# A change to a kernel

A Trainium2 kernel in Tile. Each change is traced through the code before it is run; then its result is given, and at the end why.

## The inputs

From the reference program:

~~~python
D_MODEL = 2048
BATCH = 1
SEQ = 256
DEPTH = 2
PLE_DIM = 256
D_FF = 4 * D_MODEL
N_EVEN = (DEPTH + 1) // 2
N_ODD = DEPTH // 2
NORM_EPS = 1e-6
POOL_WINDOWS = (2, 4, 8, 16)
POOL_GROUP = D_MODEL // 16
POOL_WIDTH = POOL_GROUP * len(POOL_WINDOWS)
GLA_HEADS = 4
GLA_WIDTH = D_MODEL - POOL_WIDTH
GLA_DV = GLA_WIDTH // GLA_HEADS
GLA_DK = GLA_DV // 2
GLA_QK = GLA_HEADS * GLA_DK
GLA_GATE_RANK = 16
GLA_TAU = 16.0
GLA_CHUNK = 64
EVEN_SPLITS = (POOL_WIDTH, POOL_WIDTH + GLA_QK, POOL_WIDTH + 2 * GLA_QK,
               POOL_WIDTH + 2 * GLA_QK + GLA_WIDTH, POOL_WIDTH + 2 * GLA_QK + 2 * GLA_WIDTH)
EVEN_IN = POOL_WIDTH + 2 * GLA_QK + 2 * GLA_WIDTH + GLA_GATE_RANK
EVEN_MIX = POOL_WIDTH + GLA_WIDTH
RWKV_HEAD = 64
RWKV_WIDTH = D_MODEL // 2
RWKV_HEADS = RWKV_WIDTH // RWKV_HEAD
RWKV_DECAY_RANK = 64
RWKV_A_RANK = 64
RWKV_GATE_RANK = 160
RWKV_IN = 3 * RWKV_WIDTH + RWKV_DECAY_RANK + RWKV_A_RANK + RWKV_GATE_RANK
RWKV_LN_EPS = 64e-5
DIL_HEAD = 128
~~~

The reference program's inputs, by name, type and shape:

~~~text
x: float32 [1, 256, 2048]
p: float32 [2, 1, 256, 256]
norm_mix_pre: float32 [2, 2048]
norm_mix_post: float32 [2, 2048]
norm_ffn_pre: float32 [2, 2048]
norm_ffn_post: float32 [2, 2048]
ev_w_in: float32 [1, 2048, 5136]
ev_w_out: float32 [1, 2048, 2048]
pool_w: float32 [1, 4, 128, 128]
pool_scale: float32 [1, 512]
gla_gate_w2: float32 [1, 16, 768]
gla_gate_b: float32 [1, 768]
gla_norm: float32 [1, 384]
od_w_in: float32 [1, 2048, 6432]
od_w_out: float32 [1, 2048, 2048]
rwkv_mu: float32 [1, 3360]
rwkv_w0: float32 [1, 1024]
rwkv_w2: float32 [1, 64, 1024]
rwkv_a0: float32 [1, 1024]
rwkv_a2: float32 [1, 64, 1024]
rwkv_g2: float32 [1, 160, 1024]
rwkv_k_k: float32 [1, 1024]
rwkv_k_a: float32 [1, 1024]
rwkv_r_k: float32 [1, 16, 64]
rwkv_ln_w: float32 [1, 1024]
rwkv_ln_b: float32 [1, 1024]
ffn_up: float32 [2, 2048, 8192]
ffn_down: float32 [2, 8192, 2048]
ple_proj: float32 [2, 256, 2048]
ple_gate: float32 [2, 2048, 2048]
ple_norm: float32 [2, 2048]
~~~

## The kernel

This version passes the check below. Parts that the changes do not touch are left out, as marked.

~~~python
import math
from contextlib import ExitStack
import numpy as np
import concourse.bass as bass
import concourse.tile as tile
from concourse import mybir
F32 = mybir.dt.float32
F32R = mybir.dt.float32r
U8 = mybir.dt.uint8
AF = mybir.ActivationFunctionType
ALU = mybir.AluOpType
# ... lines 12 to 17 stand in the diff
FF = 8192
EPS = 1e-6
LN_EPS = 64e-5
KAPPA = math.exp(-0.5)
WINDOWS = (2, 4, 8, 16)
# ... lines 23 to 26 left out
for _name, _n in (("mix_pre", 32), ("ffn_pre", 32), ("ple", 32), ("pool_scale", 4), ("gate_b", 6),
                  ("mu_l", 3), ("mu_r", 8), ("mu_k", 8), ("mu_v", 8), ("w0", 8), ("a0", 8),
                  ("k_k", 8), ("k_a", 8), ("r_k", 8), ("ln_w", 8), ("ln_b", 8)):
# ... lines 30 to 33 left out
for _name, _n in (("ident", 128), ("band", 4 * 384), ("mask_g", 128), ("ones", 128), ("ones64", 128),
                  ("pick", 62), ("eye32", 1024), ("reset", 256), ("cos", 128), ("sin", 128), ("lnw", 384),
# ... lines 36 to 38 left out
def constants():
# ... lines 40 to 42 left out
    out["ident"] = np.eye(P, dtype=np.float32)
    band = np.zeros((P, 4, 384), np.float32)
    for g, w in enumerate(WINDOWS):
        full = np.zeros((S, S), np.float32)
        for tt in range(S):
# ... lines 48 to 53 left out
    same = (i[:, None] // 64) == (i[None, :] // 64)
# ... lines 55 to 59 left out
    out["eye32"] = np.broadcast_to(np.eye(32).reshape(1, -1), (P, 1024))
    out["ones"] = same.astype(np.float32)
    out["ones64"] = same.astype(np.float32) / 64
    out["reset"] = np.broadcast_to((t % 64 != 0).astype(np.float32), (P, S))
    inv = (10000.0 ** (-np.arange(64, dtype=np.float32) / np.float32(64))).astype(np.float32)
    ang = t.astype(np.float32)[:, None] * inv[None, :]
# ... lines 66 to 71 left out
    lnw = np.where(w > 0, np.log(np.maximum(w, 1)), -1e30).astype(np.float32)
    out["lnw"] = np.concatenate([lnw[:128, :128], lnw[128:]], 1)
    gla = np.zeros((P, 8, P))
    for n, m in enumerate(LEVELS):
        blk = (i[:, None] // (2 * m)) == (i[None, :] // (2 * m))
        gla[:, n] = blk & (i[:, None] % (2 * m) < m) & (i[None, :] % (2 * m) >= m)
# ... lines 78 to 83 stand in the diff
        self.parts, self.taps = parts, taps or {}
        pool = lambda name, bufs, **kw: ctx.enter_context(tc.tile_pool(name=name, bufs=bufs, **kw))
        self.const = pool("const", 1)
        self.keep = pool("keep", 1)
        self.wr, self.wh, self.wl = pool("wr", 4), pool("wh", 3), pool("wl", 3)
        self.tp = pool("tp", 18)
        self.acc = pool("acc", ACB, space=PSUM)
        self.mp = pool("mp", MPB, space=PSUM)
        self.dl = pool("dl", DLB, space=PSUM)
        self.small = pool("small", 3)
        self.junk = pool("junk", 2)
        self.rbp = pool("rbp", 1)
        nc = self.nc
        self.vec = self.const.tile([P, NVEC], F32, name="vec")
        nc.sync.dma_start(out=self.vec, in_=a["vec"])
        self.ident = self.const.tile([P, P], F32, name="ident")
        nc.sync.dma_start(out=self.ident, in_=self.cst("ident"))
        self.one = self.const.tile([P, P], F32, name="one")
        nc.vector.memset(self.one, 1.0)
        self.eps = self.const.tile([P, 2], F32, name="eps")
        nc.vector.memset(self.eps[:, 0:1], EPS)
        nc.vector.memset(self.eps[:, 1:2], LN_EPS)
        self.x = [[self.keep.tile([P, 512], F32, name=f"x{tt}{c}") for c in range(4)] for tt in range(2)]
        self.ls = None
        self.load_x(0)
        self.pre = None
        if parts is None or parts[0] != "even":
            for c in range(1, 4):
                self.load_x(c)
    def load_x(self, c):
        for tt in range(2):
            self.nc.sync.dma_start(out=self.x[tt][c], in_=self.a["x"][tt * P:(tt + 1) * P, c * 512:(c + 1) * 512])
    def layer(self, i):
        if self.ls is not None:
# ... lines 118 to 120 left out
        lp = self.ls.enter_context(self.tc.tile_pool(name=f"ls{i}", bufs=1))
# ... lines 122 to 124 left out
        for k in range(2):
            ps = self.mp.tile([P, 512], F32, name="mp")
            for tt in range(2):
                nc.tensor.transpose(ps[:, tt * P:(tt + 1) * P], pin[:, tt, k * P:(k + 1) * P], self.ident)
# ... lines 129 to 140 left out
    def mask(self, out, name):
        n = CST[name][1]
        raw = self.wr.tile([P, 1024], F32, name="raw")
        self.nc.sync.dma_start(out=raw[:, :n], in_=self.cst(name))
        self.nc.vector.tensor_copy(out=out.rearrange("p l i -> p (l i)"), in_=raw[:, :n])
    def v(self, name, i):
        o, n = VECS[name]
        assert i < n
        return self.vec[:, o + i:o + i + 1]
# ... lines 150 to 152 left out
    def load(self, src):
        nc = self.nc
        _, a, n = src.shape
        raw = self.wr.tile([P, 1024], F32, name="raw")
        hi = self.wh.tile([P, 1024], F32R, name="hi")
# ... lines 158 to 160 left out
        nc.scalar.copy(out=hi[:, :w], in_=raw[:, :w])
        nc.vector.tensor_tensor(out=lo[:, :w], in0=raw[:, :w], in1=hi[:, :w].bitcast(F32), op=ALU.subtract)
        return (hi[:, :w].rearrange("p (a n) -> p a n", n=n), lo[:, :w].rearrange("p (a n) -> p a n", n=n))
    def split(self, ps, hi, lo, scale=None):
# ... lines 165 to 173 left out
        return (self.tp.tile([P, S], F32R, name="th"), self.tp.tile([P, S], F32R, name="tl"))
    def bform_g(self, w, xT, c0, n, sink, pre=()):
        nc = self.nc
        kts = len(xT)
        per = max(1, 1024 // n)
        ps = [self.acc.tile([P, 512], F32, name="acc") for _ in range(2)]
        k = 0
        while k < kts:
            a = min(per, kts - k)
            wh, wl = pre[k // per] if k // per < len(pre) else self.load_b(w, k, a, c0, n)
            for j in range(a):
                xh, xl = xT[k + j]
                first, last = k + j == 0, k + j == kts - 1
                for tt in range(2):
                    t = slice(tt * P, (tt + 1) * P)
                    nc.tensor.matmul(ps[tt][:, :n], xh[:, t], wh[:, j], start=first, stop=False)
                    nc.tensor.matmul(ps[tt][:, :n], xh[:, t], wl[:, j], start=False, stop=False)
                    nc.tensor.matmul(ps[tt][:, :n], xl[:, t], wh[:, j], start=False, stop=last)
                    if last:
                        sink(tt, ps[tt][:, :n])
                    yield 3 * n / 2400
            k += a
    def load_b(self, w, k, a, c0, n):
        return self.load(w[k * P:(k + a) * P, c0:c0 + n].rearrange("(a p) n -> p a n", p=P))
    def bform(self, *args, **kw):
        for _ in self.bform_g(*args, **kw):
            pass
    def aform_g(self, w, xT, c0, ps):
        nc = self.nc
        kts = len(xT)
        for k in range(0, kts, 8):
            wh, wl = self.load(w[k * P:(k + 8) * P, c0:c0 + P].rearrange("(a p) n -> p a n", p=P))
            for j in range(8):
                xh, xl = xT[k + j]
                nc.tensor.matmul(ps, wh[:, j], xh, start=k + j == 0, stop=False)
                nc.tensor.matmul(ps, wh[:, j], xl, start=False, stop=False)
                nc.tensor.matmul(ps, wl[:, j], xh, start=False, stop=k + j == kts - 1)
                yield 3 * S / 2400
    def aform(self, *args):
        for _ in self.aform_g(*args):
            pass
    def rstd(self, ssq, n, eps=0):
        nc = self.nc
        r = self.small.tile(list(ssq.shape), F32, name="rstd")
        nc.scalar.activation(out=r, in_=ssq, func=AF.Sqrt, bias=self.eps[:ssq.shape[0], eps:eps + 1], scale=1.0 / n)
        nc.vector.reciprocal(out=r, in_=r)
# ... lines 220 to 224 left out
            ps = self.mp.tile([P, 512], F32, name="mp")
# ... lines 226 to 266 left out
        xT = self.xT(lambda k: self.v("ffn_pre", i * KT + k))
# ... lines 268 to 286 left out
                    ps = self.acc.tile([P, 512], F32, name="acc")
# ... lines 288 to 318 left out
        xT = self.xT(lambda k: self.v("ple", i * KT + k))
# ... lines 320 to 338 left out
        ps = self.mp.tile([P, 512], F32, name="mp")
        for tt in range(2):
# ... lines 341 to 344 left out
        nc.scalar.copy(out=rb, in_=ps[:, :S])
        return r, rb
    def even(self):
        nc, tc, a = self.nc, self.tc, self.a
        H, DK, DV = 4, 192, 384
# ... lines 350 to 354 left out
        xT = self.xT(lambda k: self.v("mix_pre", k))
        with ExitStack() as st:
            cp = st.enter_context(tc.tile_pool(name="ev_c", bufs=1))
# ... lines 358 to 384 left out
            ps = self.mp.tile([P, 512], F32, name="mp")
# ... lines 386 to 391 left out
                ps = self.mp.tile([P, 512], F32, name="mp")
# ... lines 393 to 409 left out
                    ps = self.acc.tile([P, 512], F32, name="acc")
# ... lines 411 to 428 left out
            def scores(left, right, jt, it):
                ps = self.mp.tile([P, 512], F32, name="mp")
                for h in range(H):
                    for e, (lh, j) in enumerate(left[h]):
                        nc.tensor.matmul(ps[:, h * P:(h + 1) * P], lh[:, jt * P:(jt + 1) * P],
                                         right[:, j * S + it * P:j * S + (it + 1) * P], start=e == 0, stop=e == 1)
                return ps.rearrange("p (h i) -> p h i", i=P)
# ... lines 436 to 449 left out
            for n in range(8):
                lk, rq = (kT, qT) if n == 7 else (level(LEVELS[n]),) * 2
                lh = halves(lk, n)
# ... lines 453 to 463 left out
                ps = self.mp.tile([P, 512], F32, name="mp")
# ... lines 465 to 470 left out
                ps = self.mp.tile([P, 512], F32, name="mp")
# ... lines 472 to 475 left out
            for c in range(3):
                self.bform(w, xT, VV + 512 * c, 512,
                           lambda tt, ps: nc.scalar.mul(out=vv[tt][:, 512 * c:512 * (c + 1)], in_=ps,
                                                        mul=r[:, tt:tt + 1]))
# ... lines 480 to 482 left out
            for h in range(H):
                for tt in range(2):
                    ps = self.mp.tile([P, 512], F32, name="mp")
                    hs = slice(h * DV, (h + 1) * DV)
# ... lines 487 to 493 left out
                    ro = self.rstd(ssq, DV)
# ... lines 495 to 498 left out
            for h in range(H):
                hs = slice(h * DV, (h + 1) * DV)
                def sink(tt, ps):
# ... lines 502 to 510 left out
                    ps = self.mp.tile([P, 512], F32, name="mp")
# ... lines 512 to 517 left out
    def odd(self):
        nc, tc, a = self.nc, self.tc, self.a
        R0, K0, V0, L0, Q0 = 0, 1024, 2048, 3072, 3360
        w = a["od_w_in"]
        MU_R, MU_K, MU_V = 3, 11, 19
        xT = self.xT(lambda k: self.v("mix_pre", KT + k))
        rstd, rb = self.rows(self.x_ms())
        xs = nc.dram_tensor("x_spill", (8, P, 512), F32).ap()
        for tt in range(2):
            for c in range(4):
                nc.sync.dma_start(out=xs[4 * tt + c], in_=self.x[tt][c])
        co, dout = ([self.x[e][j // 2][:, (j % 2) * S:(j % 2 + 1) * S] for j in range(8)] for e in range(2))
        sc = nc.dram_tensor("rwkv_ops", (8, P, 5, S), F32).ap()
        ch = lambda t: t.rearrange("p (c t) -> p c t", t=64)
        mp = lambda: self.mp.tile([P, 512], F32, name="mp")
        H = [slice(64 * h, 64 * h + 64) for h in range(2)]
        mul = lambda o, x, y: nc.vector.tensor_tensor(out=o, in0=x, in1=y, op=ALU.mult)
        with ExitStack() as st:
            opened = lambda name, bufs, s=st: s.enter_context(tc.tile_pool(name=name, bufs=bufs))
            cp = opened("od_c", 1)
            zp = opened("od_z", 1)
# ... lines 539 to 542 left out
            mask = const(cp, "mask_g").rearrange("p (o t) -> p o t", o=2)
            ones, ones64 = const(cp, "ones"), const(cp, "ones64")
            L_all = cp.tile([P, 32, 64], F32, name="L_all")
            E_all = cp.tile([P, 32, 32], F32, name="E_all")
# ... lines 547 to 549 left out
            nc.vector.tensor_scalar(out=omu, in0=self.vec[:, m0:m0 + 27], scalar1=-1.0, scalar2=1.0,
                                    op0=ALU.mult, op1=ALU.add)
            o = VECS["k_a"][0]
            oka = cp.tile([P, 8], F32, name="oka")
            nc.vector.tensor_scalar(out=oka, in0=self.vec[:, o:o + 8], scalar1=-1.0, scalar2=1.0,
                                    op0=ALU.mult, op1=ALU.add)
            o = VECS["w0"][0]
            wa0 = cp.tile([P, 16], F32, name="wa0")
            nc.vector.tensor_scalar(out=wa0, in0=self.vec[:, o:o + 16], scalar1=0.5, scalar2=None, op0=ALU.mult)
            def shift(z, i, out):
                n = z.shape[0]
                nc.scalar.mul(out=out, in_=z, mul=omu[:n, i:i + 1])
                nc.vector.scalar_tensor_tensor(out=out[:, 1:], in0=z[:, :S - 1], scalar=self.vec[:n, m0 + i:m0 + i + 1],
# ... lines 563 to 575 stand in the diff
                pa = opened("od_a", 1, sa)
                p8 = opened("od_a8", 8, sa)
                p2 = opened("od_a2", 2, sa)
                reset = const(pa, "reset")
                pick = const(pa, "pick")
# ... lines 581 to 603 stand in the diff
                    nc.tensor.matmul(ps[:, S:512], w2a2[:, pc], la, start=True, stop=True)
                    cs = p2.tile([P, S], F32, name="cs")
                    sigmoid(cs, ps[:, :S], wa0[:, p:p + 1])
                    nc.vector.tensor_tensor_scan(out=cs, data0=reset, data1=cs, initial=0.0, op0=ALU.mult, op1=ALU.add)
                    nc.scalar.activation(out=e1s[p], in_=cs, func=AF.Exp, scale=-KAPPA)
# ... lines 609 to 633 stand in the diff
                                                   op0=ALU.mult, op1=ALU.mult)
                    nc.vector.scalar_tensor_tensor(out=ar[:, :, 0, 1:], in0=ch(kk)[:, :, 1:], scalar=-1.0,
                                                   in1=ch(e1)[:, :, :63], op0=ALU.mult, op1=ALU.mult)
                    nc.vector.tensor_scalar(out=ar[:, :, 0, 0], in0=ch(kk)[:, :, 0], scalar1=-1.0, scalar2=None,
                                            op0=ALU.mult)
                    mul(bv, kk, ra)
                    mul(bv, bv, e2)
                    nc.vector.tensor_scalar(out=ra, in0=ra, scalar1=self.v("k_a", p), scalar2=oka[:, p:p + 1],
# ... lines 642 to 662 stand in the diff
            nc.sync.dma_start(out=g2[:, 0], in_=a["rwkv_g2"][0:128, :])
# ... lines 664 to 692 stand in the diff
                Ab, Rb, Tb, Bb, Kb, Vb = BD[p % 2]
                e, m = EB[p % 2], MB[p % 2]
                ar = c2.tile([P, 4, 2, 64], F32, name="ar")
                nc.sync.dma_start(out=ar, in_=sc[p, :, 0:2].rearrange("p a b -> p (a b)")
                                  .rearrange("p (c o t) -> p c o t", o=2, t=64))
                four = lambda ap: ap.rearrange("p (c t) -> p c t", t=P)
                for h in H:
                    arv = sc[p, h, 0:2].rearrange("p a b -> p (a b)").rearrange("p (c o t) -> p c o t", o=2, t=64)
                    nc.sync.dma_start(out=Kb[h, :, h], in_=ch(sc[p, h, 4]))
                    nc.sync.dma_start(out=Bb[h, :, h], in_=ch(sc[p, h, 3]))
                    nc.sync.dma_start(out=Ab[h, :, h], in_=arv[:, :, 0])
# ... lines 704 to 745 stand in the diff
                    nc.tensor.matmul(px[:, :P], m[:, c, 0], T[:, 2, c], start=True, stop=state is None)
                    if state is not None:
# ... lines 748 to 766 stand in the diff
                            nc.vector.tensor_scalar(out=new, in0=pn, scalar1=dec, scalar2=None, op0=ALU.mult)
                        else:
                            nc.scalar.mul(out=state_d, in_=state, mul=dec)
# ... lines 770 to 787 stand in the diff
                nc.vector.tensor_tensor(out=y, in0=y, in1=t1, op=ALU.add)
# ... lines 789 to 794 stand in the diff
            for t in (cos, sin):
                for tt in range(2):
# ... lines 797 to 804 stand in the diff
                    o = d2.tile([P, 2, 2, 64], F32, name="ro")
                    t = d1.tile([P, 2, 2, 64], F32, name="rt")
                    mul(o[:, :, 0], pv[:, :, 0], cb)
                    mul(t[:, :, 0], pv[:, :, 1], sb)
                    mul(o[:, :, 1], pv[:, :, 1], cb)
# ... lines 810 to 826 stand in the diff
                    nc.tensor.matmul(ps[:, P:384], qT[:, h, P:S], kT[:, h], start=True, stop=True)
                    pr = d2.tile([P, 384], F32, name="pr")
                    nc.vector.tensor_tensor(out=pr, in0=ps[:, :384], in1=lnw, op=ALU.add)
                    mx = self.small.tile([P, 4], F32, name="mx")
                    parts = (slice(0, P), slice(P, 384))
                    for n, sl in enumerate(parts):
                        nc.vector.tensor_reduce(out=mx[:, n:n + 1], in_=pr[:, sl], axis=mybir.AxisListType.X,
                                                op=ALU.max, negate=True)
                        nc.scalar.activation(out=pr[:, sl], in_=pr[:, sl], func=AF.Exp, bias=mx[:, n:n + 1],
                                             accum_out=mx[:, 2 + n:3 + n])
                    nc.vector.reciprocal(out=mx[:, 2:4], in_=mx[:, 2:4])
# ... lines 838 to 858 stand in the diff
                self.split(co[p] if p < 8 else dout[p - 8], *mixT[p])
            for tt in range(2):
                for c in range(4):
                    nc.sync.dma_start(out=self.x[tt][c], in_=xs[4 * tt + c])
        self.out_proj(mixT, a["od_w_out"], 1)
    def out_proj(self, mixT, w, i):
        nc, tc = self.nc, self.tc
        self.layer(i)
        with tc.tile_pool(name=f"oy{i}", bufs=1) as yp:
            g = self.gains(yp, self.a["mix_post"][i:i + 1, :])
            y = [[yp.tile([P, 512], F32, name=f"y{tt}{c}") for c in range(4)] for tt in range(2)]
            part = self.small.tile([P, 2, 4], F32, name="ypart")
            for c in range(4):
                def sink(tt, ps):
                    self.note(part, tt, c, ps)
                    nc.vector.tensor_tensor(out=y[tt][c], in0=ps, in1=g[:, c * 512:(c + 1) * 512], op=ALU.mult)
                self.bform(w, mixT, c * 512, 512, sink)
            self.add_post(y, part)
    def run(self):
        parts = self.parts or ("even", "ffn0", "ple0", "odd", "ffn1", "ple1")
        for part in parts:
            if part[:-1] in ("ffn", "ple"):
                getattr(self, part[:-1])(int(part[-1]))
            else:
                getattr(self, part)()
            if "x_" + part in self.taps:
                for tt in range(2):
                    for c in range(4):
                        self.nc.sync.dma_start(out=self.taps["x_" + part][tt * P:(tt + 1) * P, c * 512:(c + 1) * 512],
                                               in_=self.x[tt][c])
_OUT = (1, S, D)
def arrays(inputs):
    g = {n: np.ascontiguousarray(np.asarray(v)) for n, v in inputs.items()}
    col = lambda v, n: np.ascontiguousarray(v.reshape(n, P).T)
# ... lines 893 to 914 left out
def build(nc, arrs, parts=None, taps=()):
# ... lines 916 to 919 left out
    tp = {n: nc.dram_tensor(f"tap_{n}", shape, F32, kind="ExternalOutput").ap() for n, shape in taps}
# ... lines 921 to 931 left out
~~~

## The check

Each version is built for the chip and then run in the instruction-level simulator with its race detector on. The run must end, and the outputs must be finite and agree with the reference within bounds. A version can fail by a data race, a semaphore race, a deadlock, NaN or inf, wrong values, a read of memory that it has not written, or a refusal by the build. The simulator fills memory that was never written with NaN and refuses most reads of bytes that still belong to an earlier tile. Tile gives a tile its slot at its first write; tiles of one tag take their slots in the order in which the code first writes them, while other ready work may be reordered; a deadlock over slots is found when the kernel is built.

## Change 1, to the kernel above

~~~diff
--- before.py
+++ after.py
@@ -12,6 +12,7 @@
 PSUM = bass.MemoryType.PSUM
 P = 128
 ACB, MPB, DLB = 3, 4, 1
+CW = 0.6
 S = 256
 D = 2048
 KT = D // P
@@ -78,6 +79,38 @@
     gla[:, 7] = np.eye(P)
     out["gla"] = gla
     return np.ascontiguousarray(np.concatenate([np.asarray(out[n], np.float32).reshape(P, -1) for n in CST], 1))
+class Drive:
+    def __init__(self):
+        self.t, self.chains, self.streams = 0.0, [], []
+    def chain(self, gen, wait=0.0, then=None):
+        self.chains.append([self.t + wait, gen, then])
+    def stream(self, gen, then=None):
+        self.streams.append((gen, then))
+    def run(self, until):
+        while not until():
+            for c in self.chains:
+                if c[0] <= self.t:
+                    break
+            else:
+                if not self.streams:
+                    self.t = min(c[0] for c in self.chains)
+                    continue
+                gen, then = self.streams[0]
+                try:
+                    self.t += next(gen)
+                except StopIteration:
+                    self.streams.pop(0)
+                    if then:
+                        then()
+                continue
+            try:
+                cost, wait = next(c[1])
+                self.t += cost
+                c[0] = self.t + wait
+            except StopIteration:
+                self.chains.remove(c)
+                if c[2]:
+                    c[2]()
 class Trunk:
     def __init__(self, ctx, tc, a, out, parts=None, taps=None):
         self.tc, self.nc, self.a, self.out = tc, tc.nc, a, out
@@ -563,13 +596,16 @@
                                                in1=out[:, 1:], op0=ALU.mult, op1=ALU.add)
             def project(c0, i, out):
                 ps = self.acc.tile([P, 512], F32, name="acc")
-                self.aform(w, xT, c0, ps[:, :S])
+                yield from self.aform_g(w, xT, c0, ps[:, :S])
                 z = zp.tile([P, S], F32, name="z")
                 mul(z, ps[:, :S], rb)
                 shift(z, i, out)
             def sigmoid(t, src, bias=0.0):
                 nc.scalar.activation(out=t, in_=src, func=AF.Tanh, scale=0.5, bias=bias)
                 nc.vector.tensor_scalar(out=t, in0=t, scalar1=0.5, scalar2=0.5, op0=ALU.mult, op1=ALU.add)
+            vs = dout
+            drive = Drive()
+            st.enter_context(tc.manual_schedule(engines={mybir.EngineType.PE}))
             lg, lh = (cp.tile([P, S], F32, name=n) for n in ("lg", "lh"))
             nc.gpsimd.memset(lh, 0.0)
             with ExitStack() as sa:
@@ -581,23 +617,30 @@
                 w2a2 = pa.tile([P, 1024], F32, name="w2a2")
                 nc.sync.dma_start(out=w2a2[0:64], in_=a["rwkv_w2"])
                 nc.sync.dma_start(out=w2a2[64:128], in_=a["rwkv_a2"])
+                p3 = opened("od_a3", 3, sa)
                 zl = pa.tile([P, 2, 288], F32, name="zl")
-                self.bform(w, xT, L0, 288, lambda tt, ps: nc.scalar.mul(out=zl[:, tt], in_=ps, mul=rstd[:, tt:tt + 1]))
                 lw, la, lz = (pa.tile([P, S], F32, name=n) for n in ("lw", "la", "lz"))
                 nc.gpsimd.memset(lw, 0.0)
                 nc.gpsimd.memset(la, 0.0)
-                for i, n in ((0, P), (1, P), (2, 32)):
-                    ps = mp()
-                    for tt in range(2):
-                        nc.tensor.transpose(ps[:n, tt * P:(tt + 1) * P], zl[:, tt, i * P:i * P + n], self.ident)
-                    shift(ps[:n, :S], i, (lz, lg, lh)[i][:n])
-                nc.scalar.activation(out=lw[0:64], in_=lz[0:64], func=AF.Tanh)
-                nc.vector.tensor_copy(out=la[64:128], in_=lz[64:128])
-                sigmoid(lg, lg)
-                sigmoid(lh[:32], lh[:32])
+                inv = pa.tile([P, S], F32, name="inv")
+                nc.gpsimd.memset(inv, 0.0)
+                bd = [pa.tile([P, 4, P], F32, name=f"bd{n}") for n in range(2)]
+                for t in bd:
+                    nc.gpsimd.memset(t, 0.0)
                 ks, e1s, e2s, rates = ([p8.tile([P, S], F32, name=n) for _ in range(8)] for n in ("k", "e1", "e2", "ra"))
-                pn = mp()
-                for p in range(8):
+                done = dict(low=False, norms=0, ops=0)
+                def low():
+                    for i, n in ((0, P), (1, P), (2, 32)):
+                        ps = mp()
+                        for tt in range(2):
+                            nc.tensor.transpose(ps[:n, tt * P:(tt + 1) * P], zl[:, tt, i * P:i * P + n], self.ident)
+                        shift(ps[:n, :S], i, (lz, lg, lh)[i][:n])
+                        yield 0.22, 0.0
+                    nc.scalar.activation(out=lw[0:64], in_=lz[0:64], func=AF.Tanh)
+                    nc.vector.tensor_copy(out=la[64:128], in_=lz[64:128])
+                    sigmoid(lg, lg)
+                    sigmoid(lh[:32], lh[:32])
+                def rate(p):
                     pc = slice(p * P, (p + 1) * P)
                     ps = mp()
                     nc.tensor.matmul(ps[:, 0:S], w2a2[:, pc], lw, start=True, stop=True)
@@ -609,25 +652,31 @@
                     nc.scalar.activation(out=e2s[p], in_=cs, func=AF.Exp, scale=KAPPA)
                     sigmoid(rates[p], ps[:, S:], wa0[:, 8 + p:9 + p])
                     nc.gpsimd.tensor_copy(out=decay[:, p], in_=ch(e1s[p])[:, :, 63])
-                    project(K0 + p * P, MU_K + p, ks[p])
+                    yield 0.87, 0.0
+                pn = mp()
+                def norm(p):
                     sq = p2.tile([P, S], F32, name="sq")
                     nc.scalar.activation(out=sq, in_=ks[p], func=AF.Square, scale=self.v("k_k", p))
+                    yield 0.0, 0.8
                     nc.tensor.matmul(pn[:32, :S], pick[:, 30 - 2 * p:62 - 2 * p], sq, start=p == 0, stop=p == 7)
-                inv = pa.tile([P, S], F32, name="inv")
-                nc.gpsimd.memset(inv, 0.0)
-                nc.scalar.activation(out=inv[:32], in_=pn[:32, :S], func=AF.Sqrt)
-                nc.vector.tensor_scalar(out=inv[:32], in0=inv[:32], scalar1=1e-12, scalar2=None, op0=ALU.max)
-                nc.vector.reciprocal(out=inv[:32], in_=inv[:32])
-                bd = [pa.tile([P, 4, P], F32, name=f"bd{n}") for n in range(2)]
-                for t in bd:
-                    nc.gpsimd.memset(t, 0.0)
-                for p in range(8):
-                    ps = mp()
+                    yield 0.43, 0.0
+                def normed():
+                    done["norms"] += 1
+                    if done["norms"] == 8:
+                        nc.scalar.activation(out=inv[:32], in_=pn[:32, :S], func=AF.Sqrt)
+                        nc.vector.tensor_scalar(out=inv[:32], in0=inv[:32], scalar1=1e-12, scalar2=None, op0=ALU.max)
+                        nc.vector.reciprocal(out=inv[:32], in_=inv[:32])
+                        for p in range(8):
+                            drive.chain(operands(p), 3.0 + 5 * p)
+                ops_ = [None] * 8
+                def operands(p):
                     sel = p2.tile([P, 2, 64], F32, name="sel")
                     nc.gpsimd.tensor_copy(out=sel, in_=self.ident[:, 2 * p:2 * p + 2, None].broadcast_to([P, 2, 64]))
+                    yield 0.0, 0.5
+                    ps = mp()
                     nc.tensor.matmul(ps[:, :S], sel.rearrange("p h d -> p (h d)"), inv, start=True, stop=True)
                     k, e1, e2, ra = ks[p], e1s[p], e2s[p], rates[p]
-                    op = p2.tile([P, 5, S], F32, name="op")
+                    op = ops_[p] = p3.tile([P, 5, S], F32, name="op")
                     ar = op[:, 0:2].rearrange("p a b -> p (a b)").rearrange("p (c o t) -> p c o t", o=2, t=64)
                     kk, bv, kb = op[:, 2], op[:, 3], op[:, 4]
                     nc.vector.scalar_tensor_tensor(out=kk, in0=k, scalar=self.v("k_k", p), in1=ps[:, :S],
@@ -642,21 +691,41 @@
                                             op0=ALU.mult, op1=ALU.add)
                     mul(k, k, ra)
                     mul(kb, k, e2)
-                    b = bd[p % 2]
                     for h in H:
-                        nc.scalar.copy(out=b[h, :, h], in_=ch(bv)[h])
-                    r = p2.tile([P, S], F32, name="r")
-                    project(R0 + p * P, MU_R + p, r)
-                    mul(ar[:, :, 1], ch(r), ch(e1))
-                    nc.vector.scalar_tensor_tensor(out=co[p], in0=r, scalar=self.v("r_k", p), in1=k,
+                        nc.scalar.copy(out=bd[p % 2][h, :, h], in_=ch(bv)[h])
+                    yield 0.43, 0.0
+                def inner(p, r):
+                    op = ops_[p]
+                    ar = op[:, 0:2].rearrange("p a b -> p (a b)").rearrange("p (c o t) -> p c o t", o=2, t=64)
+                    mul(ar[:, :, 1], ch(r), ch(e1s[p]))
+                    nc.vector.scalar_tensor_tensor(out=co[p], in0=r, scalar=self.v("r_k", p), in1=ks[p],
                                                    op0=ALU.mult, op1=ALU.mult)
+                    yield 0.0, 2.2
                     pg = mp().rearrange("p (c o t) -> p c o t", o=2, t=64)
                     for c in range(4):
-                        nc.tensor.matmul(pg[:, c], b[:, c], ar[:, c], start=True, stop=True)
+                        nc.tensor.matmul(pg[:, c], bd[p % 2][:, c], ar[:, c], start=True, stop=True)
                     nc.scalar.copy(out=L_all[:, 4 * p:4 * p + 4], in_=pg[:, :, 0])
-                    nc.vector.tensor_tensor(out=ch(kk), in0=pg[:, :, 1], in1=mask[:, 1:2].broadcast_to([P, 4, 64]),
+                    nc.vector.tensor_tensor(out=ch(op[:, 2]), in0=pg[:, :, 1], in1=mask[:, 1:2].broadcast_to([P, 4, 64]),
                                             op=ALU.mult)
                     nc.sync.dma_start(out=sc[p], in_=op)
+                    done["ops"] += 1
+                    yield 0.87, 0.0
+                def after_low():
+                    for p in range(8):
+                        drive.chain(rate(p), 3.0 + 5 * p)
+                drive.stream(self.bform_g(w, xT, L0, 288, lambda tt, ps: nc.scalar.mul(
+                    out=zl[:, tt], in_=ps, mul=rstd[:, tt:tt + 1])), lambda: drive.chain(low(), 1.0, after_low))
+                for p in range(8):
+                    drive.stream(project(K0 + p * P, MU_K + p, ks[p]), lambda p=p: drive.chain(norm(p), 1.2, normed))
+                def project_r(p):
+                    r = p2.tile([P, S], F32, name="r")
+                    yield from project(R0 + p * P, MU_R + p, r)
+                    drive.chain(inner(p, r), 0.8)
+                for p in range(8):
+                    drive.stream(project_r(p))
+                for p in range(8):
+                    drive.stream(project(V0 + p * P, MU_V + p, vs[p]))
+                drive.run(lambda: done["ops"] == 8 and not drive.chains)
             c1, c2, c3 = opened("od_1", 1), opened("od_2", 2), opened("od_3", 3)
             g2 = c1.tile([P, 2, 1024], F32, name="g2")
             nc.gpsimd.memset(g2[:, 1], 0.0)
@@ -664,29 +733,32 @@
             nc.sync.dma_start(out=g2[0:32, 1], in_=a["rwkv_g2"][128:160, :])
             BD = [[c1.tile([P, 4, P], F32, name=f"{m}bd{n}") for m in "ARTBKV"] for n in range(2)]
             EB = [c1.tile([P, 4, P], F32, name=f"EB{n}") for n in range(2)]
-            LB = c1.tile([P, 4, P], F32, name="LB")
+            LB, DB = (c1.tile([P, 4, P], F32, name=n) for n in ("LB", "DB"))
             MB = [c1.tile([P, 4, 2, P], F32, name=f"MB{n}") for n in range(2)]
-            for t in BD[0] + BD[1] + EB + [LB] + MB:
+            for t in BD[0] + BD[1] + EB + [LB, DB] + MB:
                 nc.gpsimd.memset(t, 0.0)
-            vs = dout
             sb = tc.tile_pool(name="od_sub", bufs=1)
             pb = sb.__enter__()
             G, Dn = (pb.tile([P, 32, 32], F32, name=n) for n in ("G", "Dn"))
             nc.sync.dma_start(out=Dn, in_=self.cst("eye32").rearrange("p (t s) -> p t s", s=32))
-            for q in range(4):
-                qs, b = slice(32 * q, 32 * q + 32), 32 * (q % 2)
-                nc.vector.transpose(out=G[qs], in_=L_all[qs, :, b:b + 32].rearrange("s u t -> s t u"))
-            def eliminate(s):
-                tmp = pb.tile([P, 256], F32, name="tmp")
-                n, m = 31 - s, s + 1
-                tv = tmp[:, :n * m].rearrange("p (t j) -> p t j", j=m)
-                mul(tv, G[:, m:, s:s + 1].broadcast_to([P, n, m]), Dn[:, s:s + 1, :m].broadcast_to([P, n, m]))
-                nc.vector.tensor_tensor(out=Dn[:, m:, :m], in0=Dn[:, m:, :m], in1=tv, op=ALU.add)
-            for p in range(8):
-                for s in range(4 * p, min(4 * p + 4, 31)):
-                    eliminate(s)
-                project(V0 + p * P, MU_V + p, vs[p])
-            nc.vector.transpose(out=E_all.rearrange("p u t -> p t u"), in_=Dn)
+            def invert():
+                for q in range(4):
+                    qs, b = slice(32 * q, 32 * q + 32), 32 * (q % 2)
+                    nc.vector.transpose(out=G[qs], in_=L_all[qs, :, b:b + 32].rearrange("s u t -> s t u"))
+                    yield 0.0, 2.0
+                for s in range(31):
+                    tmp = pb.tile([P, 256], F32, name="tmp")
+                    n, m = 31 - s, s + 1
+                    tv = tmp[:, :n * m].rearrange("p (t j) -> p t j", j=m)
+                    mul(tv, G[:, m:, s:s + 1].broadcast_to([P, n, m]), Dn[:, s:s + 1, :m].broadcast_to([P, n, m]))
+                    nc.vector.tensor_tensor(out=Dn[:, m:, :m], in0=Dn[:, m:, :m], in1=tv, op=ALU.add)
+                    yield 0.0, 0.3 + 0.0035 * n * m
+                nc.vector.transpose(out=E_all.rearrange("p u t -> p t u"), in_=Dn)
+                nc.vector.transpose(out=L_all[:, :, 0:32].rearrange("p u s -> p s u"),
+                                    in_=Dn.rearrange("p t s -> p s t"))
+                yield 0.0, 2.0
+            drive.chain(invert(), 1.5)
+            drive.run(lambda: not drive.chains)
             sb.__exit__(None, None, None)
             def pair(p):
                 pc, us = slice(p * P, (p + 1) * P), slice(4 * p, 4 * p + 4)
@@ -704,42 +776,42 @@
                     nc.sync.dma_start(out=Rb[h, :, h], in_=arv[:, :, 1])
                     nc.sync.dma_start(out=Tb[h, :, h], in_=ch(sc[p, h, 2]))
                     nc.scalar.copy(out=Vb[h, :, h], in_=ch(vs[p])[h])
+                for q in range(4):
+                    qs = slice(32 * q, 32 * q + 32)
+                    nc.scalar.copy(out=e[qs, :, qs], in_=E_all[qs, us])
+                for h in range(2):
+                    q0, q1 = slice(64 * h, 64 * h + 32), slice(64 * h + 32, 64 * h + 64)
+                    nc.scalar.copy(out=LB[q0, :, q1], in_=L_all[q0, us, 32:64])
+                    nc.vector.tensor_copy(out=DB[q0, :, q0], in_=L_all[q0, us, 0:32])
+                yield 0.0, 2.0
+                ps = four(mp())
+                for c in range(4):
+                    nc.tensor.matmul(ps[:, c], LB[:, c], DB[:, c], start=True, stop=True)
+                cd = c1.tile([P, 4, P], F32, name="cd")
+                nc.scalar.copy(out=cd, in_=ps)
+                yield 0.87, 0.9
+                ps = four(mp())
+                for c in range(4):
+                    nc.tensor.matmul(ps[:, c], cd[:, c], e[:, c], start=True, stop=True)
+                for h in range(2):
+                    q0, q1 = slice(64 * h, 64 * h + 32), slice(64 * h + 32, 64 * h + 64)
+                    nc.vector.tensor_copy(out=e[q0, :, q1], in_=ps[q0, :, q1])
+                yield 0.87, 0.5
+                T = c2.tile([P, 3, 4, P], F32, name="T")
+                for n, t in ((2, Vb), (1, Kb), (0, Bb)):
+                    ps = four(mp())
+                    for c in range(4):
+                        nc.tensor.transpose(ps[:, c], t[:, c], self.ident)
+                    nc.scalar.copy(out=T[:, n], in_=ps)
+                    yield 0.44, 0.3
                 pg = mp().rearrange("p (c o t) -> p c o t", o=2, t=64)
                 for c in range(4):
                     nc.tensor.matmul(pg[:, c], Kb[:, c], ar[:, c], start=True, stop=True)
                 for h in H:
                     nc.vector.tensor_tensor(out=m[h, :, :, h], in0=pg[h],
                                             in1=mask[h, None].broadcast_to([64, 4, 2, 64]), op=ALU.mult)
-                T = c2.tile([P, 3, 4, P], F32, name="T")
-                for n, t in enumerate((Bb, Kb, Vb)):
-                    ps = four(mp())
-                    for c in range(4):
-                        nc.tensor.transpose(ps[:, c], t[:, c], self.ident)
-                    nc.scalar.copy(out=T[:, n], in_=ps)
-                for q in range(4):
-                    qs = slice(32 * q, 32 * q + 32)
-                    nc.scalar.copy(out=e[qs, :, qs], in_=E_all[qs, us])
-                for h in range(2):
-                    q0, q1 = slice(64 * h, 64 * h + 32), slice(64 * h + 32, 64 * h + 64)
-                    nc.gpsimd.memset(e[q0, :, q1], 0.0)
-                    nc.scalar.copy(out=LB[q0, :, q1], in_=L_all[q0, us, 32:64])
-                ps = four(mp())
-                for c in range(4):
-                    nc.tensor.transpose(ps[:, c], e[:, c], self.ident)
-                dm, cd = (c1.tile([P, 4, P], F32, name=n) for n in ("dm", "cd"))
-                nc.scalar.copy(out=dm, in_=ps)
-                ps = four(mp())
-                for c in range(4):
-                    nc.tensor.matmul(ps[:, c], LB[:, c], dm[:, c], start=True, stop=True)
-                nc.scalar.copy(out=cd, in_=ps)
-                ps = four(mp())
-                for c in range(4):
-                    nc.tensor.matmul(ps[:, c], cd[:, c], e[:, c], start=True, stop=True)
-                for h in range(2):
-                    q0, q1 = slice(64 * h, 64 * h + 32), slice(64 * h + 32, 64 * h + 64)
-                    nc.vector.tensor_copy(out=e[q0, :, q1], in_=ps[q0, :, q1])
+                yield 0.87, 1.2
                 y = c2.tile([P, S], F32, name="y")
-                py = mp()
                 state = None
                 for c in range(4):
                     px = mp()
@@ -748,19 +820,16 @@
                         nc.tensor.matmul(px[:, :P], Ab[:, c], state, start=False, stop=True)
                     xx = c2.tile([P, P], F32, name="xx")
                     nc.vector.tensor_copy(out=xx, in_=px[:, :P])
+                    yield 0.22 if c == 0 else 0.44, CW
                     nc.tensor.matmul(px[:, P:S], e[:, c], xx, start=True, stop=True)
                     uu = c2.tile([P, P], F32, name="uu")
                     nc.vector.tensor_copy(out=uu, in_=px[:, P:S])
+                    yield 0.22, CW
+                    old = state
                     if c < 3:
                         pn = px[:, S:S + P]
                         nc.tensor.matmul(pn, T[:, 1, c], T[:, 2, c], start=True, stop=False)
                         nc.tensor.matmul(pn, T[:, 0, c], uu, start=False, stop=True)
-                    yc = py[:, c * P:(c + 1) * P]
-                    nc.tensor.matmul(yc, uu, Tb[:, c], start=True, stop=False)
-                    if state is not None:
-                        nc.tensor.matmul(yc, state, Rb[:, c], start=False, stop=False)
-                    nc.tensor.matmul(yc, T[:, 2, c], m[:, c, 1], start=False, stop=True)
-                    if c < 3:
                         new = c3.tile([P, P], F32, name="st")
                         dec = decay[:, p, c:c + 1]
                         if state is None:
@@ -770,18 +839,28 @@
                             nc.vector.scalar_tensor_tensor(out=new, in0=pn, scalar=dec, in1=state_d,
                                                            op0=ALU.mult, op1=ALU.add)
                         state, state_d = new, c2.tile([P, P], F32, name="sd")
-                for h in H:
-                    nc.scalar.copy(out=ch(y[h]), in_=four(py[h])[:, :, h])
+                        yield 0.44, CW
+                    yc = px[:, 384:]
+                    nc.tensor.matmul(yc, uu, Tb[:, c], start=True, stop=False)
+                    if old is not None:
+                        nc.tensor.matmul(yc, old, Rb[:, c], start=False, stop=False)
+                    nc.tensor.matmul(yc, T[:, 2, c], m[:, c, 1], start=False, stop=True)
+                    for h in H:
+                        nc.scalar.copy(out=y[h, 64 * c:64 * c + 64], in_=yc[h, h])
+                    yield 0.65 if c else 0.44, 0.0 if c < 3 else 0.9
                 ps = mp()
                 nc.tensor.matmul(ps[:, :S], ones64, y, start=True, stop=True)
                 nc.vector.tensor_tensor(out=y, in0=y, in1=ps[:, :S], op=ALU.subtract)
                 t1 = c2.tile([P, S], F32, name="t1")
                 nc.scalar.activation(out=t1, in_=y, func=AF.Square)
-                nc.tensor.matmul(ps[:, S:], ones64, t1, start=True, stop=True)
-                nc.scalar.activation(out=t1, in_=ps[:, S:], func=AF.Sqrt, bias=self.eps[:, 1:2])
+                yield 0.44, 1.2
+                pv = mp()
+                nc.tensor.matmul(pv[:, :S], ones64, t1, start=True, stop=True)
+                nc.scalar.activation(out=t1, in_=pv[:, :S], func=AF.Sqrt, bias=self.eps[:, 1:2])
                 nc.vector.reciprocal(out=t1, in_=t1)
                 mul(y, y, t1)
                 nc.scalar.activation(out=y, in_=y, func=AF.Identity, scale=self.v("ln_w", p), bias=self.v("ln_b", p))
+                yield 0.44, 0.5
                 ps = mp()
                 nc.tensor.matmul(ps[:, :S], ones, co[p], start=True, stop=True)
                 mul(t1, ps[:, :S], vs[p])
@@ -789,6 +868,7 @@
                 for n in range(2):
                     nc.tensor.matmul(ps[:, S:], g2[:, n, pc], (lg, lh)[n], start=n == 0, stop=n == 1)
                 mul(co[p], y, ps[:, S:])
+                yield 1.31, 0.0
             d1, d2 = opened("od_d", 1), opened("od_e", 2)
             cos, sin = const(d1, "cos"), const(d1, "sin")
             lnw = const(d1, "lnw")
@@ -797,8 +877,8 @@
                     nc.vector.tensor_scalar(out=t[:, tt * 64:tt * 64 + 64], in0=t[:, tt * 64:tt * 64 + 64],
                                             scalar1=rstd[:, tt:tt + 1], scalar2=None, op0=ALU.mult)
             ac = lambda: self.dl.tile([P, 512], F32, name="dl")
-            def rope(c0, scale, dst):
-                ps2 = self.dl.tile([P, 512], F32, name="dl").rearrange("p (h t) -> p h t", t=S)
+            def rope(c0, dst, n, scale, then=None):
+                ro = []
                 def sink(tt, ps):
                     pv = ps.rearrange("p (h two i) -> p h two i", h=2, two=2)
                     cb, sb = (t[:, None, tt * 64:tt * 64 + 64].broadcast_to([P, 2, 64]) for t in (cos, sin))
@@ -810,17 +890,18 @@
                     mul(t[:, :, 1], pv[:, :, 0], sb)
                     nc.vector.tensor_tensor(out=o[:, :, 0], in0=o[:, :, 0], in1=t[:, :, 0], op=ALU.subtract)
                     nc.vector.tensor_tensor(out=o[:, :, 1], in0=o[:, :, 1], in1=t[:, :, 1], op=ALU.add)
-                    for e in range(2):
-                        nc.tensor.transpose(ps2[:, e, tt * P:(tt + 1) * P], o[:, e].rearrange("p two i -> p (two i)"),
-                                            self.ident)
-                self.bform(w, xT, c0, S, sink)
-                nc.scalar.mul(out=dst, in_=ps2, mul=scale)
-            def dilated(j):
-                qT, kT, vt = (d1.tile([P, 2, S], F32, name=n) for n in ("qT", "kT", "vt"))
-                self.bform(w, xT, Q0 + 2048 + j * S, S,
-                           lambda tt, ps: nc.scalar.mul(out=vt[:, tt], in_=ps, mul=rstd[:, tt:tt + 1]))
-                rope(Q0 + 1024 + j * S, 1.0, kT)
-                rope(Q0 + j * S, P ** -0.5, qT)
+                    ro.append(o)
+                def turn():
+                    ps2 = ac().rearrange("p (h t) -> p h t", t=S)
+                    for tt in range(2):
+                        for e in range(2):
+                            nc.tensor.transpose(ps2[:, e, tt * P:(tt + 1) * P],
+                                                ro[tt][:, e].rearrange("p two i -> p (two i)"), self.ident)
+                    dst[n] = d1.tile([P, 2, S], F32, name=n + "T")
+                    nc.scalar.mul(out=dst[n], in_=ps2, mul=scale)
+                    yield 0.44, 0.0
+                drive.stream(self.bform_g(w, xT, c0, S, sink), lambda: drive.chain(turn(), 2.0, then))
+            def attend(j, qT, kT, vt):
                 for h in range(2):
                     ps = ac()
                     nc.tensor.matmul(ps[:, 0:P], qT[:, h, 0:P], kT[:, h, 0:P], start=True, stop=True)
@@ -838,21 +919,49 @@
                     for n, sl in enumerate(parts):
                         nc.vector.tensor_scalar(out=pr[:, sl], in0=pr[:, sl], scalar1=mx[:, 2 + n:3 + n], scalar2=None,
                                                 op0=ALU.mult)
+                    yield 0.65, 3.5
                     ps = ac()
                     for n in range(3):
                         nc.tensor.transpose(ps[:, n * P:(n + 1) * P], pr[:, n * P:(n + 1) * P], self.ident)
                     pt = d1.tile([P, 384], F32, name="pt")
                     nc.scalar.copy(out=pt, in_=ps[:, :384])
+                    yield 0.33, 0.9
                     hs = slice(h * P, (h + 1) * P)
                     ps = ac()
                     nc.tensor.matmul(ps[:, 0:P], vt[:, 0, hs], pt[:, 0:P], start=True, stop=True)
                     nc.tensor.matmul(ps[:, P:S], vt[:, 0, hs], pt[:, P:S], start=True, stop=False)
                     nc.tensor.matmul(ps[:, P:S], vt[:, 1, hs], pt[:, S:384], start=False, stop=True)
                     nc.scalar.copy(out=dout[2 * j + h], in_=ps[:, :S])
-            for p in range(8):
-                pair(p)
+                    yield 0.65, 0.0
+            last = []
+            def dilated(j):
+                t = {}
+                def values():
+                    t["v"] = d1.tile([P, 2, S], F32, name="vt")
+                    yield from self.bform_g(w, xT, Q0 + 2048 + j * S, S, lambda tt, ps: nc.scalar.mul(
+                        out=t["v"][:, tt], in_=ps, mul=rstd[:, tt:tt + 1]))
+                def ready():
+                    g = attend(j, t["q"], t["k"], t["v"])
+                    if j < 3:
+                        drive.chain(g, 0.8)
+                    else:
+                        last.append(g)
+                drive.stream(values())
+                rope(Q0 + 1024 + j * S, t, "k", 1.0)
+                rope(Q0 + j * S, t, "q", P ** -0.5, ready)
+            left = [0]
+            def paired(p):
+                left[0] += 1
+                if p + 2 < 8:
+                    drive.chain(pair(p + 2), 6.0, lambda: paired(p + 2))
+            for p in range(2):
+                drive.chain(pair(p), 6.0 + 5 * p, lambda p=p: paired(p))
             for j in range(4):
                 dilated(j)
+            drive.run(lambda: left[0] == 8 and not drive.chains and not drive.streams)
+            for g in last:
+                for _ in g:
+                    pass
             mixT = []
             for p in range(16):
                 mixT.append(self.newT())
~~~

### Trace

1. The diff, in order.
 - `CW` and class `Drive`: a virtual clock `t`, a list of chains and a queue of streams. These decide the order in which code is traced.
 - `project` becomes a generator, and PE goes under `manual_schedule`.
 - Phase a: `low`, `rate`, `norm`, `operands` and `inner` as chains. Tag `op` moves to `p3` (3 slots); `bd[p % 2]`, `inv`, `pn` and `ops_` are used.
 - New `DB`. The inversion becomes `invert`, which also writes D transposed into `L_all[:, :, 0:32]`.
 - `pair` as a generator: tags `T`, `xx`, `uu`, `st`, `sd`, `cd`; `py` is replaced by `px[:, 384:]`.
 - `rope`, `turn` and `attend`: `dl` (1 slot), `qT`, `kT`, `vt` in `d1` (1 slot each), `ro` in `d2`. The final driver runs two pair chains beside twelve bform streams.

2. Drive. A chain with `c[0] <= t` runs before a stream, the earlier in the list first. A segment is traced, its cost is added, then its wait. A stream step costs its yield: `3 * n / 2400` = 0.32 for n = 256, so one 256-column bform costs 16 x 2 x 0.32 = 10.24, and one aform 5.12.

3. `DB` and the correction. `LB` holds [q0, q1] and `DB` [q0, q0], so cd = LB.T @ DB has rows q1 and columns q0. Then cd.T @ e reads only e's q1 rows. Can the old e[q0, q1] of pair p-2 leak, now that its memset is gone? Those rows meet zero rows of cd, and the block is finite. Closed.

4. `px[:, 384:]`: columns 0-127, 128-255, 256-383 and 384-511 are four disjoint ranges of one bank. Does a later start lose data? The accumulating group at `pn` finishes before `yc` starts, and `yc` finishes before the next tile. The Trainium skill's PSUM page has `first_mm` clear bits, not data. Closed.

5. PSUM tag `mp`, 4 slots. Phase a holds `pn` across yields and the other tiles within one segment. Two pair chains hold one `px` each, plus short tiles. `cd` has one slot, but chain A's read is traced before anything chain B needs from its own `cd`. `st`, 3 slots: two chains may want four, yet the chain that wrote its new state first also reaches its old state's last read first. Closed.

6. Can `inner(0)` run before `operands(0)` sets `ops_[0]`? With T at the end of the K streams, norm(7) ends at T+2.67 and operands(0) is due at 5.67. It runs at 5.87, and its second segment is due at 6.37. inner(0) is due at 5.55 + 0.8 = 6.35. The clock steps from 6.19 to 6.51, where both are due, and operands(0) is earlier in the list. Closed, narrowly.

7. `bd[p % 2]` is one fixed tile, not a rotating slot. Does operands(7) overwrite `bd[1]` before inner(5) multiplies it? R stream 5 ends near T+38.5 (six times 5.12, plus chain costs), so inner(5)'s second segment is due near 41.5. operands(7) is due at 40.67, and its copy segment near 41.2, ahead in the list. The copy appears to be traced first, which would give pair 5 the bv of pair 7. The margin is a few tenths, so this stays a possible wrong value.

8. `vt` has one slot in `d1`. Writers: `out=t["v"][:, tt]` in the sink of `values()`. Last reader: `nc.tensor.matmul(ps[:, 0:P], vt[:, 0, hs], ...)` and its neighbours in the third segment of `attend`, h = 1. Is values(j+1) traced after that? Let T be the end of stream q(j), where values(j+1) starts. With no pair chain running:
 - `turn` at 2.0, ending 2.44; `ready` adds attend at 3.24.
 - h = 0: 3.24 + 0.65 + 3.5 = 7.39; + 0.33 + 0.9 = 8.62; + 0.65 = 9.27.
 - h = 1: 9.27 + 0.65 + 3.5 = 13.42; + 0.33 + 0.9 = 14.65, the vt read at the earliest.
 - values(j+1): its sink for tt 0 comes after thirty steps, 9.6, plus chain costs 0.44 + 0.65 + 0.33 + 0.65 + 0.65 = 2.72, so at 12.32.
 The write to the new `vt` is traced before the last read of the old one.

9. Are pairs still running at j = 2 to 3? A pair costs about 12.25, waits about 14.7 and has a 6.0 start wait, near 41 with contention. Four in sequence end near 165. Nine streams (92) plus all pair costs (98) plus attends come to about 200. So the pairs are finished at this boundary, and step 8's figures apply. Where pairs are still running at a boundary, they slow the stream, and attend generally finishes first.

10. Does the early write only wait? The ACT write of vt(3) needs vt(2)'s slot, whose release needs every accessor, including attend(2)'s h = 1 matmuls. PE keeps traced order. After the sinks (12.32 and 12.64), the k(3) stream begins at about 12.96. `acc` has 3 slots: values(3) holds two, unread because ACT waits for `vt`. k(3) tt 0 takes the third. k(3) tt 1, at about 13.28, needs a fourth. It waits on the values(3) sinks, these on vt(2), and vt(2) on PE matmuls traced at 14.65 or later, behind k(3) tt 1. The cycle is closed. Step granularity only delays attend further.

11. Other one-slot tags. `kT(j+1)` is written only after a further whole stream plus 2.0, about T+22, after attend's end near 15.3. `qT` comes later still. `ro` has two slots: turn reads both 2.0 after the stream, before the next sink at 9.6. `dl` is used inside single segments. These close.

12. Weighing. The cycle in step 10 follows from fixed virtual times with more than one unit of margin, and is found when slots are assigned at build. The `bd` overwrite of step 7 would show only in values, after a run. The forecast is a slot deadlock over `vt` and `acc` under the fixed PE order.

Verdict before the run: it deadlocks (chance of passing: 12 in 100).

### Result

The version deadlocked.

~~~text
DeadlockException: Deadlock detected!
Tile th_16465 (needed by I-16467, InstTensorCopy from kernel.py::200) is waiting for a slot of tag 'th' (without tag= or offset=, a tile's tag is its name) of pool 'tp' (bufs=18); all of that tag's slots are held by th_10960, th_10967, th_10974, th_10981, th_10988, th_10995, th_11002, th_11009, th_11016, th_11023, th_11030, th_11037, th_11044, th_11051, th_11058, th_11065, th_16457, th_16461.
Tile vt_15476 (needed by I-15640, InstActivation from kernel.py::941) is waiting for a slot of tag 'vt' (without tag= or offset=, a tile's tag is its name) of pool 'od_d' (bufs=1); all of that tag's slots are held by vt_14395.
Tile acc_15646 (needed by I-15656, InstMatmult from kernel.py::222) is waiting for a slot of tag 'acc' (without tag= or offset=, a tile's tag is its name) of pool 'acc' (bufs=3); all of that tag's slots are held by acc_15477, acc_15478, acc_15645.
Tile hi_15749 (needed by I-15752, InstTensorCopy from kernel.py::194) is waiting for a slot of tag 'hi' (without tag= or offset=, a tile's tag is its name) of pool 'wh' (bufs=3); all of that tag's slots are held by hi_15648, hi_15689, hi_15719.
Tile raw_15893 (needed by I-15896, InstDMACopy from kernel.py::193) is waiting for a slot of tag 'raw' (without tag= or offset=, a tile's tag is its name) of pool 'wr' (bufs=4); all of that tag's slots are held by raw_15748, raw_15796, raw_15833, raw_15863.
If the tiles on a line above must be live at the same time, raise bufs= for their tag or give some of them another tag.
  line 1038, in kernel: build(nc, arrs)
  line 1030, in build: with tile.TileContext(nc) as tc:
~~~

## Trying a fix

Steps 8 and 10 found it. `vt_15476`, written at line 941, waits on `vt_14395`; its sinks keep `acc_15477` and `acc_15478`, `acc_15645` takes the third slot, and `acc_15656`'s place is wanted by `acc_15646` for I-15656. The `th`, `hi` and `raw` lines follow. Values must stream last.

~~~diff
--- before.py
+++ after.py
@@ -692,9 +692,9 @@
                     mul(k, k, ra)
                     mul(kb, k, e2)
-                    for h in H:
-                        nc.scalar.copy(out=bd[p % 2][h, :, h], in_=ch(bv)[h])
                     yield 0.43, 0.0
                 def inner(p, r):
                     op = ops_[p]
+                    for h in H:
+                        nc.scalar.copy(out=bd[p % 2][h, :, h], in_=ch(op[:, 3])[h])
                     ar = op[:, 0:2].rearrange("p a b -> p (a b)").rearrange("p (c o t) -> p c o t", o=2, t=64)
                     mul(ar[:, :, 1], ch(r), ch(e1s[p]))
@@ -780,9 +780,9 @@
                     qs = slice(32 * q, 32 * q + 32)
                     nc.scalar.copy(out=e[qs, :, qs], in_=E_all[qs, us])
+                yield 0.0, 2.0
                 for h in range(2):
                     q0, q1 = slice(64 * h, 64 * h + 32), slice(64 * h + 32, 64 * h + 64)
                     nc.scalar.copy(out=LB[q0, :, q1], in_=L_all[q0, us, 32:64])
                     nc.vector.tensor_copy(out=DB[q0, :, q0], in_=L_all[q0, us, 0:32])
-                yield 0.0, 2.0
                 ps = four(mp())
                 for c in range(4):
@@ -947,7 +947,7 @@
                     else:
                         last.append(g)
-                drive.stream(values())
                 rope(Q0 + 1024 + j * S, t, "k", 1.0)
-                rope(Q0 + j * S, t, "q", P ** -0.5, ready)
+                rope(Q0 + j * S, t, "q", P ** -0.5)
+                drive.stream(values(), ready)
             left = [0]
             def paired(p):
~~~

Due chains precede stream steps, so `attend` ends within about 11.2 of stream time, while the next `vt` write comes after about 30. Its `kT` and `qT` reads end near 6.5, before the next turn past 12. Filling `bd` in `inner` removes step 7's risk, and filling `LB` and `DB` beside their matmuls keeps the two pair chains apart. No space is added. The single `cd` slot and unseen wrong values remain the risks. Chance of passing: 83 in 100.

The patched version passed the check.

The run bears out that streaming `values()` last cures the deadlock; the patched version was not run on a chip. In the cause, "`acc_15656`'s place" is wrong: I-15656 is the instruction, and the tile is `acc_15646`. "Values must stream last" is too strict: any order or slot count that puts the old `vt` tile's last PE read ahead of the PE work that waits on the new one would do. The patch gives up the 2.0 wait between filling `LB` and `DB` and their matmuls; `attend` still starts after all three of its group's streams, as in change 1. No run tested those hunks or `bd`'s alone.

## Why change 1 failed

A tile's slot is freed after its last accessor, and PE under `manual_schedule` keeps traced order. So the last PE read of a tile whose slot is reused has to be traced before PE work that depends on the reusing tile's write. The check's description gives when a slot is assigned; that PE keeps traced order is inferred from `manual_schedule` in the code and fits the message. Before the change, `dilated(j)` traced all reads of its `vt` before `dilated(j + 1)` wrote a new one.

On a chip. The build stops while the instructions are being ordered, so no program exists and nothing reaches a chip.

On a chip. The build stops while the instructions are being ordered, so no program exists and nothing reaches a chip.

The trace in hindsight. Steps 8 and 10 decided it; their figures recount, and the message shows three `acc` holders and the single `vt` slot.

One figure in step 11 is low: with the chain costs counted, k(j+1) ends near T+24.2, so `kT(j+1)` is written near T+26, not T+22. That is still after attend's end near 15.3, so the tag closes as stated. Step 9 rested on an estimate, "near 41 with contention", and the message does not print which group stuck.

Step 7's possible second fault was never run. Its times recount: operands(7) copies into `bd[1]` near 41.2, and inner(5) reads near 41.5. The patched version fills `bd[p % 2]` in `inner(p)` itself, 2.2 before the read and two R streams before the next fill of the same tile.

The trace did not weigh that `LB` and `DB` are fixed tiles shared by two pair chains. The patched version fills them in the segment that reads them. Whether either order had gone wrong is not settled by these results.

To carry over. When generators interleave work under a fixed PE order, compare, for each tag, the traced time of the last PE read of the tile whose slot is reused with that of the reusing tile's first write. Then count how many accumulator slots the stalled sinks hold before PE reaches that read.
